# A change to a kernel

A Trainium2 kernel in Tile. Each change is traced through the code before it is run; then its result is given, and at the end why.

## The inputs

From the reference program:

~~~python
D_MODEL = 1024
BATCH = 1
SEQ = 256
DEPTH = 2
CHUNK = 64
N_MIXERS = 2
N_A_LAYERS = (DEPTH + 1) // 2
N_B_LAYERS = DEPTH // 2
EPS = 1e-6
RET_HEADS = 4
RET_QK_DIM = D_MODEL // RET_HEADS
RET_V_DIM = 2 * RET_QK_DIM
RET_V_WIDTH = RET_HEADS * RET_V_DIM
RET_IN_WIDTH = 2 * D_MODEL + 2 * RET_V_WIDTH
ROPE_BASE = 10000.0
SGU_BLOCK = 128
SGU_GROUPS = 8
SGU_FFN = 6 * D_MODEL
SGU_HALF = SGU_FFN // 2
SGU_GROUP_DIM = SGU_HALF // SGU_GROUPS
PEER_HEADS = 8
PEER_NKEYS = 128
PEER_EXPERTS = PEER_NKEYS * PEER_NKEYS
PEER_KEY_DIM = 256
PEER_HALF = PEER_KEY_DIM // 2
PEER_TOPK = 16
PEER_TOKEN_BLOCK = 128
kernel_name = "hybrid_retention_sgu_peer_adaln"
_drawn_inputs = setup_inputs
def setup_inputs(seed: int = 0) -> dict:
    key = jax.random.key(seed)
    ks = jax.random.split(key, 24)
    f32 = jnp.float32
    D = D_MODEL
    def nrm(k, shape, scale):
        return jax.random.normal(k, shape, f32) * scale
    return {
        "x": nrm(ks[0], (BATCH, SEQ, D), 1.0),
        "c": nrm(ks[1], (BATCH, D), 1.0),
        "positions": jnp.broadcast_to(jnp.arange(SEQ, dtype=jnp.int32), (BATCH, SEQ)),
        "norm_mix": 1.0 + nrm(ks[2], (DEPTH, D), 0.05),
        "norm_ffn": 1.0 + nrm(ks[3], (DEPTH, D), 0.05),
        "ada_w": nrm(ks[4], (DEPTH, D, 6 * D), 0.5 * D ** -0.5),
        "ada_b": nrm(ks[5], (DEPTH, 6 * D), 0.02),
        "ret_w_in": nrm(ks[6], (N_A_LAYERS, D, RET_IN_WIDTH), D ** -0.5),
        "ret_w_out": nrm(ks[7], (N_A_LAYERS, RET_V_WIDTH, D), RET_V_WIDTH ** -0.5),
        "sgu_w_in": nrm(ks[8], (N_B_LAYERS, D, SGU_FFN), D ** -0.5),
        "sgu_b_in": nrm(ks[9], (N_B_LAYERS, SGU_FFN), 0.02),
        "sgu_ln_g": 1.0 + nrm(ks[10], (N_B_LAYERS, SGU_HALF), 0.05),
        "sgu_ln_b": nrm(ks[11], (N_B_LAYERS, SGU_HALF), 0.02),
        "sgu_w_s": nrm(ks[12], (N_B_LAYERS, SGU_GROUPS, SGU_BLOCK, SGU_BLOCK), SGU_BLOCK ** -0.5),
        "sgu_b_s": 1.0 + nrm(ks[13], (N_B_LAYERS, SGU_GROUPS, SGU_BLOCK), 0.1),
        "sgu_w_out": nrm(ks[14], (N_B_LAYERS, SGU_HALF, D), SGU_HALF ** -0.5),
        "peer_w_query": nrm(ks[15], (DEPTH, D, PEER_HEADS * PEER_KEY_DIM), D ** -0.5),
        "peer_sub_keys": nrm(ks[16], (DEPTH, PEER_HEADS, 2, PEER_NKEYS, PEER_HALF), PEER_HALF ** -0.5),
        "peer_u": nrm(ks[17], (DEPTH, PEER_EXPERTS, D), D ** -0.5),
        "peer_v": nrm(ks[18], (DEPTH, PEER_EXPERTS, D), 0.5),
        "norm_final": 1.0 + nrm(ks[19], (D,), 0.05),
    }
def setup_inputs(seed=0):
    import zlib
    import numpy as np
    out = dict(_drawn_inputs(seed))
    spreads = {}
    factors = {'sgu_b_in': 5.974, 'sgu_ln_g': 4.818, 'sgu_ln_b': 8.0, 'sgu_b_s': 3.13}
    for name, (base, spread) in spreads.items():
        noise = np.random.default_rng([zlib.crc32(name.encode()), seed]).standard_normal(out[name].shape)
        drawn = base * np.exp(spread * noise) if base else spread * noise
        out[name] = __import__('jax').numpy.asarray(drawn.astype(out[name].dtype))
    for name, factor in factors.items():
        out[name] = (out[name] * factor).astype(out[name].dtype)
    return out
~~~

## The kernel

This version passes the check below. Parts that the changes do not touch are left out, as marked.

~~~python
from collections import deque
from contextlib import ExitStack
from itertools import chain
import numpy as np
import concourse.bass as bass
import concourse.tile as tile
from concourse import mybir
from concourse.masks import make_identity
from concourse._compat import with_exitstack
F32 = mybir.dt.float32
F32R = mybir.dt.float32r
F16 = mybir.dt.float16
I32 = mybir.dt.int32
U32 = mybir.dt.uint32
AF = mybir.ActivationFunctionType
ALU = mybir.AluOpType
AX = mybir.AxisListType
P = 128
T = 256
NTB = 2
D = 1024
DC = 8
EPS = 1e-6
HEADS = 4
DV = 512
HALF = 3072
GRP = 8
GD = HALF // GRP
PH = 8
TOPK = 16
NEG = -3.0e38
# ... lines 32 to 42 stand in the diff
    out = []
    rest = value
    for _ in range(parts):
        e = np.floor(np.log2(abs(rest)))
        q = 2.0 ** (e - bits + 1)
        c = np.floor(rest / q) * q
        out.append(float(c))
# ... lines 50 to 57 stand in the diff
            for dp in range(4):
                yield "ret_vg", n, dp
    for layer in range(2):
        if layer == 0:
            for hd in range(HEADS):
                for which in range(2):
                    for a in range(2):
                        yield "ret_qk", which * 8 + hd * 2 + a
            for hd in range(HEADS):
                yield from vg(hd)
                if hd:
                    for e in range(4):
                        yield "ret_out", hd * 4 - 4 + e
            for e in range(4):
                yield "ret_out", 12 + e
        else:
            for n in list(range(6, 12)) + list(range(6)):
                for dp in range(4):
                    yield "sgu_in", n, dp
            for kc in range(24):
# ... lines 78 to 91 stand in the diff
    PS = bass.MemoryType.PSUM
    cpool = ctx.enter_context(tc.tile_pool(name="const", bufs=1))
    spool = ctx.enter_context(tc.tile_pool(name="stream", bufs=3))
    hpool = ctx.enter_context(tc.tile_pool(name="hpool", bufs=2))
    mpool = ctx.enter_context(tc.tile_pool(name="small", bufs=2))
    dpool = ctx.enter_context(tc.tile_pool(name="spill", bufs=1, space=bass.MemoryType.DRAM))
    acc = ctx.enter_context(tc.tile_pool(name="acc", bufs=1, space=PS))
    work = ctx.enter_context(tc.tile_pool(name="work", bufs=4, space=PS))
    uid = [0]
    def nm(s):
        uid[0] += 1
        return f"{s}{uid[0]}"
    def ps_tile():
        return work.tile([P, 512], F32, tag="w", name=nm("ps"))
    def acc_tiles():
        return [[acc.tile([P, 512], F32, tag=f"a{b}{n}", name=nm("acc")) for n in range(2)]
# ... lines 108 to 123 stand in the diff
    ready = deque()
    def weight(*key):
        while len(ready) <= AHEAD:
# ... lines 127 to 135 stand in the diff
        return w
    def weight_group(keys):
        got = [weight(*keys[0])]
        for key in keys[1:]:
            k, w = ready.popleft()
            assert k == key, (k, key)
            got.append(w)
        return got
    def mm3(ps, ah, al, bh, bl, start, stop, after=()):
        first = nc.tensor.matmul(ps, ah, bh, start=start, stop=False)
        nc.tensor.matmul(ps, ah, bl, start=False, stop=False)
        marks["pe"] = nc.tensor.matmul(ps, al, bh, start=False, stop=stop)
        for mark in after:
            after_mark(first, mark, ORDER)
        return marks["pe"]
    marks = {"pe": None, "gate": None}
    def after_mark(inst, mark, kind=SYNC):
        if mark is not None:
            tc.add_manual_dep(inst.ins, mark.ins.name, kind, reason="pace")
        return inst
    def paced(inst, mark=None):
        return after_mark(inst, mark or marks["gate"])
    ident = cpool.tile([P, P], F32, name="ident")
    make_identity(nc, ident)
    ones = cpool.tile([P, P], F32, name="ones")
    nc.vector.memset(ones, 1.0)
    iota_f = cpool.tile([P, P], F32, name="iota_f")
    nc.gpsimd.iota(iota_f, pattern=[[1, P]], base=0, channel_multiplier=0,
                   allow_small_or_imprecise_dtypes=True)
    iota_h = cpool.tile([P, P, 2], F16, name="iota_h")
    nc.vector.tensor_copy(iota_h, iota_f.unsqueeze(2).to_broadcast([P, P, 2]))
    mhalf = cpool.tile([P, 8], F32, name="mhalf")
    nc.vector.memset(mhalf, -0.5)
    mod = cpool.tile([P, 2, 48], F32, name="mod")
    ada_b = cpool.tile([P, 2, 48], F32, name="ada_b")
    gains = cpool.tile([P, 4, DC], F32, name="gains")
    c_act = cpool.tile([P, DC], F32, name="c_act")
    c_raw = cpool.tile([P, DC], F32, name="c_raw")
    nc.sync.dma_start(c_raw, I["c"])
    nc.gpsimd.dma_start(ada_b, I["ada_b"])
# ... lines 176 to 182 stand in the diff
        o = mpool.tile([P, n], F32, tag="rs_o", name=nm("ro"))
        nc.gpsimd.tensor_tensor(r, v, mhalf[:, :n], op=ALU.pow)
        nc.vector.tensor_tensor(t, r, r, op=ALU.mult)
        nc.vector.tensor_tensor(t, t, v, op=ALU.mult)
        nc.vector.tensor_scalar(t, t, -0.5, 1.5, op0=ALU.mult, op1=ALU.add)
        nc.vector.tensor_tensor(o, r, t, op=ALU.mult)
        return o
    def sq_sum(part, dst):
        junk = mpool.tile([P, 512], F32, tag="htmp", name=nm("junk"))
        return nc.scalar.activation(junk, part, AF.Square, accum_out=dst)
    def rms_rstd(ss, n, width):
        v = mpool.tile([P, 1], F32, tag="v1", name=nm("v"))
        if n == 2:
            nc.vector.tensor_tensor(v, ss[:, 0:1], ss[:, 1:2], op=ALU.add)
            ss = v
        nc.vector.tensor_scalar(v, ss[:, 0:1], 1.0 / width, EPS, op0=ALU.mult, op1=ALU.add)
        return rsqrt(v, 1)
    def ada(layer, ks, pool, tag, wtag, bufs=2):
        for k in ks:
            a = pool.tile([P, 1024], F32, tag=tag, name=nm("ada"))
            for dc in range(DC):
                w = pool.tile([P, 1024], F32, tag=wtag, bufs=bufs, name=nm("adaw"))
                loads.append(nc.sync.dma_start(w, I["ada_w"][layer, k, dc]))
                if dc == 0:
                    op = nc.vector.tensor_scalar(a, w, c_act[:, 0:1], None, op0=ALU.mult)
                else:
                    op = nc.vector.scalar_tensor_tensor(a, w, c_act[:, dc:dc + 1], a,
                                                        op0=ALU.mult, op1=ALU.add)
                paced(op, marks["pe"])
                yield
            s = mpool.tile([P, DC], F32, tag="adas", name=nm("adas"))
            for n in range(2):
                ps = ps_tile().rearrange("p (m k) -> p m k", m=4)
                for m in range(4):
                    nc.tensor.transpose(ps[:, m, :], a[:, (n * 4 + m) * P:(n * 4 + m + 1) * P], ident)
                nc.vector.tensor_reduce(s[:, n * 4:n * 4 + 4], ps, axis=AX.X, op=ALU.add)
            nc.vector.tensor_tensor(mod[:, layer, k * 8:k * 8 + 8], s,
                                    ada_b[:, layer, k * 8:k * 8 + 8], op=ALU.add)
            yield
    def drain(g):
        for _ in g:
            pass
    def norm_to_h(xt, layer, which, update=None):
        sh = mod[:, layer, which * 24:which * 24 + 8]
        sc = mod[:, layer, which * 24 + 8:which * 24 + 16]
        gs = mpool.tile([P, DC], F32, tag="gs", name=nm("gs"))
# ... lines 229 to 255 left out
        pairs = [(b, n) for b in range(NTB) for n in range(2)]
        for b, n in pairs if update is not None else sorted(pairs, key=lambda p: p[1]):
            tb = slice(b * P, (b + 1) * P)
            tmp = mpool.tile([P, 4, P], F32, tag="htmp", name=nm("ht"))
# ... lines 260 to 282 left out
    def gate_rows(layer, k, scale=1.0):
# ... lines 284 to 293 left out
    def residual(b, n, accs, g, xin, xout, pool, tag):
        s = slice(n * 512, (n + 1) * 512)
        tmp = pool.tile([P, 512], F32, tag=tag, bufs=2, name=nm("rtmp"))
        nc.vector.tensor_tensor(tmp, accs[b][n], g[:, s], op=ALU.mult)
        nc.vector.tensor_tensor(xout[:, b, s], xin[b][:, s], tmp, op=ALU.add)
    def out_proj(accs, lh, ll, w, first):
        wh, wl = w
        for b in range(NTB):
            tb = slice(b * P, (b + 1) * P)
            for a, bb in ((lh, wh), (lh, wl), (ll, wh)):
                for n in range(2):
                    marks["pe"] = nc.tensor.matmul(
                        accs[b][n], a[:, tb], bb[:, n * 512:(n + 1) * 512],
                        start=first and a is lh and bb is wh, stop=False)
    def out_group(accs, parts, keys):
        ws = weight_group(keys)
        last = []
        for b in range(NTB):
            tb = slice(b * P, (b + 1) * P)
            before, last = last, []
            for e, ((wh, wl), (lh, ll)) in enumerate(zip(ws, parts)):
                last = []
# ... lines 316 to 319 left out
    def proj_nat(name, n, hh, hl):
        pss = [ps_tile() for _ in range(NTB)]
        for dp in range(4):
            wh, wl = weight(name, n, dp)
# ... lines 324 to 331 left out
    def proj_T(ps, key, hh, hl):
        wh, wl = weight(*key)
# ... lines 334 to 361 left out
        nc.vector.tensor_tensor(ol, ps, f(oh), op=ALU.subtract)
    def retention(xt, pool, filler):
# ... lines 364 to 379 left out
                ta = pool.tile([P, 2, T], F32, tag="ra", bufs=2, name=nm("ra"))
                tb = pool.tile([P, 2, T], F32, tag="rb", bufs=2, name=nm("rb"))
# ... lines 382 to 446 left out
        accs = acc_tiles()
# ... lines 448 to 469 left out
        drain(filler)
        project(HEADS - 1, *yt)
        return accs, grow
    def sgu(xt, pool, update):
# ... lines 474 to 484 left out
        def rows(name, n, first=False):
            t = pool.tile([P, 512], F32, tag=name, bufs=1, name=nm(name))
            src = I[name][:, n * 512:(n + 1) * 512].to_broadcast([P, 512])
# ... lines 488 to 521 left out
        for n in range(6):
# ... lines 523 to 525 left out
            for b in range(NTB):
                v = vr[:, b, s]
                nc.vector.tensor_scalar(v, v, mus[b][:, 0:1], rs[b], op0=ALU.subtract, op1=ALU.mult)
                nc.gpsimd.tensor_tensor(v, v, gr, op=ALU.mult)
                nc.gpsimd.tensor_tensor(v, v, br, op=ALU.add)
                nc.scalar.copy(vh[:, b, s], v)
                nc.vector.tensor_tensor(vl[:, b, s], v, f(vh[:, b, s]), op=ALU.subtract)
        accs = acc_tiles()
        filler = ada(1, (4, 3), hpool, "hl", "hh")
        def spatial(g):
            s = slice(g * GD, (g + 1) * GD)
            for b in range(NTB):
                ps = ps_tile()[:, :GD]
                mm3(ps, wsh[:, g, :], wsl[:, g, :], vh[:, b, s], vl[:, b, s], True, True)
                nc.vector.scalar_tensor_tensor(u[:, b, s], ps, bs[:, g:g + 1], u[:, b, s],
                                               op0=ALU.add, op1=ALU.mult)
        def turn(g):
            ph = pool.tile([P, 3, T], F32R, tag="ph", bufs=2, name=nm("ph"))
            pl = pool.tile([P, 3, T], F32R, tag="pl", bufs=2, name=nm("pl"))
            for b in range(NTB):
                pt = ps_tile()
# ... lines 547 to 549 left out
                bs_ = slice(b * P, (b + 1) * P)
# ... lines 551 to 556 left out
        nxt = turn(0)
        for g in range(GRP):
            if g + 2 < GRP:
                spatial(g + 2)
            cur, nxt = nxt, turn(g + 1) if g + 1 < GRP else None
            keys = [("sgu_out", g * 3 + e) for e in range(3)]
            if g == GRP - 1:
                drain(filler)
                out_group(accs, cur, keys)
            else:
                for e in range(3):
                    out_proj(accs, *cur[e], weight(*keys[e]), g == 0 and e == 0)
                    next(filler, None)
        return accs, grow
# ... lines 571 to 583 stand in the diff
        best = rp.tile([P, NTB, PH, TOPK], F32, tag="best", bufs=1, name=nm("best"))
        def query(h):
            q = rp.tile([P, 2, T], F32, tag="q", name=nm("q"))
            keys = rp.tile([P, 2, P], F32, tag="keys", name=nm("keys"))
            nc.sync.dma_start(keys, I["keys"][layer, h])
            ps = ps_tile().rearrange("p (a t) -> p a t", a=2)
            for a in range(2):
                proj_T(ps[:, a, :], ("peer_q", layer, h * 2 + a), hh, hl)
            nc.scalar.copy(q, ps)
            return q, keys
        def score(q, keys):
            pk = ps_tile().rearrange("p (b a k) -> p b a k", b=NTB, a=2)
            for b in range(NTB):
                for a in range(2):
                    nc.tensor.matmul(pk[:, b, a, :], q[:, a, b * P:(b + 1) * P], keys[:, a, :],
                                     start=True, stop=True)
            s = rp.tile([P, NTB, 2, P], F32, tag="s", bufs=PH, name=nm("s"))
            nc.scalar.copy(s, pk)
# ... lines 602 to 608 left out
        def route(h, s):
            top = rp.tile([P, NTB, 2, TOPK], F32, tag="top", name=nm("top"))
            ti = rp.tile([P, NTB, 2, TOPK], U32, tag="ti", name=nm("ti"))
            tif = rp.tile([P, NTB, 2, TOPK], F32, tag="tif", name=nm("tif"))
            for b in range(NTB):
                for a in range(2):
                    top16(s[:, b, a, :], top[:, b, a, :], ti[:, b, a, :])
                    yield
            nc.vector.tensor_copy(tif, ti)
            cand = rp.tile([P, NTB, TOPK, TOPK], F32, tag="cand", name=nm("cand"))
            nc.vector.tensor_tensor(
                cand,
                top[:, :, 0, :].unsqueeze(3).to_broadcast([P, NTB, TOPK, TOPK]),
                top[:, :, 1, :].unsqueeze(2).to_broadcast([P, NTB, TOPK, TOPK]),
                op=ALU.add)
            pos = rp.tile([P, NTB, TOPK], U32, tag="pos", name=nm("pos"))
            for b in range(NTB):
                top16(cand[:, b].rearrange("p a b -> p (a b)"), best[:, b, h, :], pos[:, b, :])
                yield
            pa = rp.tile([P, 2, NTB, TOPK], U32, tag="pa", name=nm("pa"))
# ... lines 629 to 632 left out
            for a in range(2):
                eq = rp.tile([P, NTB, TOPK, TOPK], F32, tag="eq", name=nm("eq"))
                paced(nc.vector.tensor_tensor(
                    eq,
                    pf[:, a].unsqueeze(3).to_broadcast([P, NTB, TOPK, TOPK]),
                    iota_f[:, :TOPK].unsqueeze(1).unsqueeze(1).to_broadcast([P, NTB, TOPK, TOPK]),
                    op=ALU.is_equal))
                nc.gpsimd.tensor_tensor(
                    eq, eq,
                    tif[:, :, a, :].unsqueeze(2).to_broadcast([P, NTB, TOPK, TOPK]),
                    op=ALU.mult)
                nc.vector.tensor_reduce(sel[a][:, :, h, :], eq, axis=AX.X, op=ALU.add)
                yield
        def gates():
            g = rp.tile([P, NTB, PH, TOPK], F32, tag="gate", bufs=1, name=nm("gate"))
            z = rp.tile([P, NTB, PH], F32, tag="z", bufs=1, name=nm("z"))
            for b in range(NTB):
                nc.vector.tensor_tensor(g[:, b], best[:, b],
                                        best[:, b, :, 0:1].to_broadcast([P, PH, TOPK]),
                                        op=ALU.subtract)
            nc.scalar.activation(g, g, AF.Exp)
            yield
            for b in range(NTB):
                nc.vector.tensor_reduce(z[:, b], g[:, b], axis=AX.X, op=ALU.add)
            nc.vector.tensor_scalar(z, z, 1.0 / GSCALE, None, op0=ALU.mult)
            nc.vector.reciprocal(z, z)
            for b in range(NTB):
                nc.vector.tensor_tensor(g[:, b], g[:, b],
                                        z[:, b].unsqueeze(2).to_broadcast([P, PH, TOPK]),
                                        op=ALU.mult)
            yield
            for which, src in enumerate((sel[0], sel[1], g)):
                ps = ps_tile()
                for b in range(NTB):
                    nc.tensor.transpose(ps[:, b * P:(b + 1) * P],
                                        src[:, b].rearrange("p h k -> p (h k)"), ident)
                nc.vector.tensor_copy(half[:, which, :], ps[:, :T])
                if which == 1:
                    nc.vector.tensor_copy(jT, ps[:, :T])
                elif which == 2:
                    nc.vector.tensor_tensor(gH[:, 1, :], ps[:, :T], gH[:, 0, :], op=ALU.subtract)
                yield
        def u_pair(ip, dst, between=None):
            ps = ps_tile().rearrange("p (a t) -> p a t", a=2)
            for a in range(2):
                proj_T(ps[:, a, :], ("peer_u", layer, ip * 2 + a), hh, hl)
# ... lines 679 to 684 stand in the diff
                yield from route(h, scores[h])
            yield from gates()
# ... lines 687 to 702 stand in the diff
            while k >= 2 and emitted < todo * (k - 1) // slots:
                next(gen, None)
                emitted += 1
# ... lines 706 to 716 stand in the diff
                src[:, t0:t0 + 4].rearrange("p (q e) -> p q e", e=2).unsqueeze(2)
                .to_broadcast([P, 2, P, 2]),
                op=ALU.is_equal)
        def gather(t0):
            oo = op.tile([P, 2, 2, P, 2], F16, tag="rb", bufs=3, name=nm("oo"))
            oj, oi = oo[:, 0], oo[:, 1]
            og = op.tile([P, 2, 2, P, 2], F16, tag="ra", name=nm("og"))
            if t0 // 4 * 5 % 16 < OJ:
                for k in range(4):
                    nc.scalar.activation(oj[:, k // 2, :, k % 2], iota_f, AF.Abs,
                                         bias=jT[:, t0 + k:t0 + k + 1], scale=-1.0)
                nc.scalar.activation(oj, oj, AF.Relu, bias=1.0, scale=-1.0)
            else:
                onehot(oj, jH, t0)
            onehot(oi, iH, t0)
            ps = acc.tile([P, 512], F32, tag=f"a{t0 // 8 % 2}{t0 // 4 % 2}",
                          name=nm("gps")).rearrange("p (t i) -> p t i", t=4)
            for q in range(2):
                t = t0 + 2 * q
                nc.vector.tensor_tensor(
                    og[:, q], oi[:, q].unsqueeze(1).to_broadcast([P, 2, P, 2]),
                    gH[:, :, t:t + 2].unsqueeze(2).to_broadcast([P, 2, P, 2]), op=ALU.mult)
                for k in range(2):
                    for e in range(2):
                        nc.tensor.matmul(ps[:, 2 * q + k, :], oj[:, q, :, k], og[:, q, e, :, k],
                                         start=e == 0, stop=e == 1)
# ... lines 743 to 752 stand in the diff
            step[0] += 1
            while emitted[0] < min(64, 64 * step[0] // (2 * nsp - LAG)):
                gather(next(quads))
# ... lines 756 to 813 stand in the diff
        for b in range(NTB):
            xb = hpool.tile([P, D], F32, tag="hh", name=nm("xin"))
            nc.gpsimd.dma_start(xb, x_dram[:, b])
            xin.append(xb)
        gstack.close()
        return accs, grow, xin
    xstack = ExitStack()
    xp = xstack.enter_context(tc.tile_pool(name="x0", bufs=1))
    x = xp.tile([P, NTB, D], F32, tag="x", name="x0")
    with tc.tile_pool(name="start", bufs=1) as pool:
        first = ada(0, (1, 0), pool, "ada", "adaw", 12)
        for _ in range(6):
            next(first)
        nc.sync.dma_start(x, I["x"])
        drain(first)
    update = None
    for layer in range(2):
        with tc.tile_pool(name=f"mixer{layer}", bufs=1) as pool:
            if layer == 0:
                accs, grow = retention(x, pool, ada(0, (2, 4, 3), pool, "ada", "adaw", 2))
            else:
                accs, grow = sgu(x, pool, update)
            xs = [x[:, 0], x[:, 1]]
            tag = "zt" if layer else "rt"
            hh, hl = norm_to_h(x, layer, 1,
                               lambda b, n: residual(b, n, accs, grow, xs, x, pool, tag))
        accs, grow, xin = peer(layer, x, hh, hl, xstack)
        xstack = ExitStack()
        xp = xstack.enter_context(tc.tile_pool(name=f"x{layer + 1}", bufs=1))
        x = xp.tile([P, NTB, D], F32, tag="x", name=nm("x"))
        def update(b, n, accs=accs, grow=grow, xin=xin, x=x, xp=xp):
            residual(b, n, accs, grow, xin, x, xp, "rtmp")
    fin = xp.tile([P, D], F32, name="fin")
    nc.gpsimd.dma_start(fin, I["norm_final"].to_broadcast([P, D]))
    for b in range(NTB):
        ss = mpool.tile([P, 2], F32, tag="ss", name=nm("ss"))
# ... lines 850 to 852 left out
        r = rms_rstd(ss, 2, D)
        for n in range(2):
            s = slice(n * 512, (n + 1) * 512)
            nc.vector.scalar_tensor_tensor(x[:, b, s], x[:, b, s], r, fin[:, s],
                                           op0=ALU.mult, op1=ALU.mult)
            nc.sync.dma_start(out[:, b, s], x[:, b, s])
    xstack.close()
def layouts(inputs):
    g = {k: np.ascontiguousarray(v) for k, v in inputs.items()}
    def cols(a):
        return a.reshape(a.shape[:-1] + (DC, P))
    def stationary(w):
        d, n = w.shape
        return w.reshape(DC, P, n // P, P).transpose(2, 1, 0, 3)
    def moving(w):
        d, n = w.shape
        return w.reshape(4, 2, P, n // 512, 512).transpose(3, 0, 2, 1, 4)
    f32 = np.float32
    r = {}
    r["x"] = g["x"].reshape(NTB, P, D).transpose(1, 0, 2)
    r["c"] = g["c"].reshape(DC, P).T
    r["positions"] = g["positions"].reshape(1, T)
    r["ada_w"] = g["ada_w"].reshape(2, DC, P, 6, 1024).transpose(0, 3, 1, 2, 4)
    r["ada_b"] = g["ada_b"].reshape(2, 48, P).transpose(2, 0, 1)
    r["gains"] = np.concatenate([cols(g["norm_mix"]), cols(g["norm_ffn"])], 0).transpose(2, 0, 1)
    w = g["ret_w_in"][0]
    r["ret_qk"] = stationary(w[:, :2048])
    r["ret_vg"] = moving(w[:, 2048:])
    r["ret_out"] = g["ret_w_out"][0].reshape(16, P, D)
    r["sgu_in"] = moving(g["sgu_w_in"][0])
    r["sgu_bin"] = g["sgu_b_in"].reshape(1, 2 * HALF)
    r["sgu_lng"] = g["sgu_ln_g"].reshape(1, HALF)
    r["sgu_lnb"] = g["sgu_ln_b"].reshape(1, HALF)
    r["sgu_ws"] = g["sgu_w_s"][0].transpose(2, 0, 1)
    r["sgu_bs"] = g["sgu_b_s"][0].T
    r["sgu_out"] = g["sgu_w_out"][0].reshape(24, P, D)
# ... lines 889 to 895 stand in the diff
    lg = np.log(f32(1.0) - f32(2.0) ** (f32(-5.0) - np.arange(HEADS, dtype=f32))).astype(np.float64)
    pos = np.arange(T)
    dist = np.abs(pos[:, None] - pos[None, :])
    seen = (pos[:, None] // 64) <= (pos[None, :] // 64)
    dec = np.exp(lg[:, None, None] * dist[None]) * seen[None] / 16.0
    r["decay"] = dec.reshape(HEADS, NTB, P, T).transpose(2, 0, 1, 3).astype(f32)
    flat = {"ret_qk": (16, P, 1024), "ret_vg": (8, 4, P, 1024), "sgu_in": (12, 4, P, 1024),
            "peer_q": (2, 16, P, 1024), "peer_u": (2, P, P, 1024)}
    return {k: np.ascontiguousarray(v).reshape(flat.get(k, v.shape)) for k, v in r.items()}
def kernel(**inputs):
    import concourse.bacc as bacc
    from concourse.bass_utils import run_bass_kernel_spmd
    arrays = layouts(inputs)
    nc = bacc.Bacc("TRN2", target_bir_lowering=False, num_devices=1)
    I = {k: nc.dram_tensor("in_" + k, v.shape, mybir.dt.from_np(v.dtype), kind="ExternalInput").ap()
         for k, v in arrays.items()}
    out = nc.dram_tensor("out", (P, NTB, D), F32, kind="ExternalOutput").ap()
    with tile.TileContext(nc, schedule_with_timeline_sim=True) as tc:
        trunk(tc, I, out)
    r = run_bass_kernel_spmd(nc, [{"in_" + k: v for k, v in arrays.items()}], core_ids=[0])
    y = r.results[0]["out"]
    return np.ascontiguousarray(y.transpose(1, 0, 2)).reshape(1, T, D)
~~~

## The check

Each version is built for the chip and then run in the instruction-level simulator with its race detector on. The run must end, and the outputs must be finite and agree with the reference within bounds. A version can fail by a data race, a semaphore race, a deadlock, NaN or inf, wrong values, a read of memory that it has not written, or a refusal by the build. The simulator fills memory that was never written with NaN and refuses most reads of bytes that still belong to an earlier tile. Tile gives a tile its slot at its first write; tiles of one tag take their slots in the order in which the code first writes them, while other ready work may be reordered; a deadlock over slots is found when the kernel is built.

## Change 1, to the kernel above

~~~diff
--- before.py
+++ after.py
@@ -32,11 +32,16 @@
 MAGIC = 12582912.0
 TWO_PI = 2.0 * np.pi
 GSCALE = 16384.0
-N0 = 72
+N0 = 32
+NR = 72
+NG = P - N0
 OJ = 8
 LAG = 4
-N1 = 128
 AHEAD = 2
+CAP = (23, 38, 23)
+NC = sum(CAP)
+BASE = (0, CAP[0], CAP[0] + CAP[1])
+FIRST = 12
 SYNC = mybir.DependencyInfo(mybir.DependencyClass.Sync, mybir.DependencyReason.DATA)
 ORDER = mybir.DependencyInfo(mybir.DependencyClass.NoSync, mybir.DependencyReason.SCHED_ONLY)
 def split_const(value, bits, parts):
@@ -50,8 +55,22 @@
         rest -= c
     return out
 def peer_v_order():
-    n0, n1 = N0 // 2, N1 // 2
-    return list(range(n0)) + list(range(n0, n1)) + list(range(n1, P // 2))
+    nat = [("n", ip) for ip in range(N0 // 2)]
+    both = [("b", c) for c in range(CAP[1] // 2)]
+    one = [("x", c) for c in range(CAP[0])]
+    rest, last = nat[FIRST:], both.pop()
+    mixed = []
+    n = max(len(both), len(one))
+    for k in range(n):
+        for group in (both, one, rest):
+            mixed += group[len(group) * k // n:len(group) * (k + 1) // n]
+    return nat[:FIRST] + mixed + [last]
+def unit_weights(layer, kind, c):
+    if kind == "n":
+        return [("peer_v", layer, c * 2 + a) for a in range(2)]
+    if kind == "b":
+        return [("peer_g", layer, BASE[1] + c * 2 + a) for a in range(2)]
+    return [("peer_g", layer, BASE[0] + c), ("peer_g", layer, BASE[2] + c)]
 def weight_order():
     def vg(hd):
         for n in (hd, HEADS + hd):
@@ -78,14 +97,10 @@
                 yield "sgu_out", kc
         for m in range(16):
             yield "peer_q", layer, m
-        for i in range(N1):
+        for i in range(P):
             yield "peer_u", layer, i
-        for ip in peer_v_order():
-            if ip * 2 >= N1:
-                for a in range(2):
-                    yield "peer_u", layer, ip * 2 + a
-            for a in range(2):
-                yield "peer_v", layer, ip * 2 + a
+        for unit in peer_v_order():
+            yield from unit_weights(layer, *unit)
 @with_exitstack
 def trunk(ctx: ExitStack, tc: tile.TileContext, I, out):
     nc = tc.nc
@@ -108,16 +123,25 @@
                 for b in range(NTB)]
     def f(ap):
         return ap.bitcast(F32)
-    def split_load(src):
-        raw = spool.tile([P, 1024], F32, tag="raw", name=nm("raw"))
+    def split_load(src, index=None):
         after = edge.popleft() if edge else (None, None, None)
-        after_mark(nc.sync.dma_start(raw, src), after[2])
+        if index is not None:
+            raw = listed["pool"].tile([P, 1024], F32, tag="vraw", bufs=5, name=nm("vraw"))
+            row_gather(raw, I["peer_v"], index)
+        else:
+            raw = spool.tile([P, 1024], F32, tag="raw", name=nm("raw"))
+            after_mark(nc.sync.dma_start(raw, src), after[2])
         hi = spool.tile([P, 1024], F32R, tag="hi", name=nm("hi"))
         lo = spool.tile([P, 1024], F32R, tag="lo", name=nm("lo"))
         after_mark(nc.scalar.copy(hi, raw), after[0], ORDER)
         after_mark(nc.vector.tensor_tensor(lo, raw, f(hi), op=ALU.subtract), after[1],
                    ORDER)
         return hi, lo
+    def row_gather(dst, table, index):
+        nc.gpsimd.indirect_dma_start(
+            out=dst, out_offset=None, in_=table,
+            in_offset=bass.IndirectOffsetOnAxis(ap=index, axis=0))
+    listed = {}
     edge = deque()
     loads = deque(maxlen=3)
     plan = weight_order()
@@ -127,9 +151,15 @@
             k = next(plan, None)
             if k is None:
                 break
+            if k[0] == "peer_g":
+                ready.append((k, split_load(None, listed["v"][:, k[2]:k[2] + 1])))
+                continue
             src = I[k[0]]
-            for j in k[1:]:
-                src = src[j]
+            if k[0] == "peer_v":
+                src = src[bass.ds((k[1] * P + k[2]) * P, P)]
+            else:
+                for j in k[1:]:
+                    src = src[j]
             ready.append((k, split_load(src)))
         k, w = ready.popleft()
         assert k == key, (k, key)
@@ -176,7 +206,22 @@
     nc.gpsimd.dma_start(gains, I["gains"])
     nc.scalar.activation(c_act, c_raw, AF.Silu)
     x_dram = dpool.tile([P, NTB, D], F32, name="x_dram")
-    a_dram = dpool.tile([P, max(N1 - N0, 2), T], F32, name="a_dram")
+    ag_dram = [dpool.tile([(NG + 1) * P, 2 * T], F32, name=f"ag_dram{n}") for n in range(2)]
+    zero = mpool.tile([P, 512], F32, tag="htmp", name="zero")
+    nc.vector.memset(zero, 0.0)
+    for ag in ag_dram:
+        nc.gpsimd.dma_start(ag[:P, :], zero)
+    pidx = cpool.tile([P, 1], F32, name="pidx")
+    nc.gpsimd.iota(pidx, pattern=[[0, 1]], base=0, channel_multiplier=1,
+                   allow_small_or_imprecise_dtypes=True)
+    below = cpool.tile([P, P], F16, name="below")
+    nc.vector.tensor_scalar(below, iota_f, pidx, None, op0=ALU.is_gt)
+    cols_h = cpool.tile([P, P, 2], F16, name="cols_h")
+    nc.vector.tensor_scalar(cols_h, iota_h, 1.0, None, op0=ALU.add)
+    rows_h = cpool.tile([P, NG], F16, name="rows_h")
+    nc.vector.tensor_copy(rows_h, cols_h[:, :NG, 0])
+    ones_h = cpool.tile([P, 2], F16, name="ones_h")
+    nc.vector.memset(ones_h, 1.0)
     def rsqrt(v, n):
         r = mpool.tile([P, n], F32, tag="rs_r", name=nm("rs"))
         t = mpool.tile([P, n], F32, tag="rs_t", name=nm("rt"))
@@ -571,13 +616,16 @@
     def peer(layer, xt, hh, hl, xstack):
         nc.scalar.dma_start(x_dram, xt)
         xstack.close()
-        n0, n1 = N0, N1
+        n0 = N0
         gstack = ExitStack()
+        ag = ag_dram[layer]
+        cells = ag.rearrange("(i j) (b g t) -> j i b g t", j=P, b=NTB, g=2)
         apool = gstack.enter_context(tc.tile_pool(name=f"apool{layer}", bufs=1))
         A = apool.tile([P, n0, T], F32, name=nm("A"))
         jT = apool.tile([P, T], F32, name=nm("jT"))
         half = apool.tile([P, 4, T], F16, name=nm("half"))
         iH, jH, gH = half[:, 0, :], half[:, 1, :], half[:, 2:4, :]
+        ap = gstack.enter_context(tc.tile_pool(name=f"spilled{layer}", bufs=2))
         rstack = ExitStack()
         rp = rstack.enter_context(tc.tile_pool(name=f"route{layer}", bufs=2))
         sel = [rp.tile([P, NTB, PH, TOPK], F32, tag=f"sel{p}", bufs=1, name=nm("sel")) for p in range(2)]
@@ -679,6 +727,15 @@
                 if a == 0 and between is not None:
                     between()
             nc.scalar.activation(dst, ps, AF.Gelu_apprx_tanh)
+        def u_rows(ip, between=None):
+            if ip * 2 < n0:
+                u_pair(ip, A[:, ip * 2:ip * 2 + 2, :], between)
+                return
+            tmp = ap.tile([P, 2, T], F32, tag="at", name=nm("at"))
+            u_pair(ip, tmp, between)
+            i1 = ip * 2 - n0 + 1
+            for b in range(NTB):
+                nc.gpsimd.dma_start(cells[:, i1:i1 + 2, b, 0, :], tmp[:, :, b * P:(b + 1) * P])
         scores = [None] * PH
         def all_routes():
             for h in range(PH):
@@ -687,16 +744,15 @@
         gen = all_routes()
         todo = PH * 8 + 5
         emitted = 0
-        slots = PH - 2 + n0 // 2
+        slots = PH - 2 + NR // 2
         q = None
-        for k in range(PH + n0 // 2):
+        for k in range(PH + NR // 2):
             marks["gate"] = marks["pe"]
             prev = q
             if k < PH:
                 q = query(k)
             else:
-                ip = k - PH
-                u_pair(ip, A[:, ip * 2:ip * 2 + 2, :])
+                u_rows(k - PH)
                 q = None
             if prev is not None:
                 scores[k - 1] = score(*prev)
@@ -706,11 +762,11 @@
         drain(gen)
         marks["gate"] = None
         rstack.close()
-        ng = P - n0
-        if ng:
-            G = gstack.enter_context(tc.tile_pool(name=f"gpool{layer}", bufs=1)).tile(
-                [P, ng, T], F32, name=nm("G"))
         op = gstack.enter_context(tc.tile_pool(name=f"onehot{layer}", bufs=2))
+        flags = op.tile([P, NTB, NG], F32, tag="flags", bufs=1, name=nm("flags"))
+        gpool = ExitStack()
+        G = [gpool.enter_context(tc.tile_pool(name=f"g{b}pool{layer}", bufs=1))
+             .tile([P, NG, P], F32, name=nm("G")) for b in range(NTB)]
         def onehot(dst, src, t0):
             nc.vector.tensor_tensor(
                 dst, iota_h.unsqueeze(1).to_broadcast([P, 2, P, 2]),
@@ -743,10 +799,15 @@
             pi = ps.rearrange("p t i -> p i t")
             av = A[:, :, t0:t0 + 4]
             nc.vector.tensor_tensor(av, pi[:, :n0, :], av, op=ALU.mult)
-            if ng:
-                nc.scalar.copy(G[:, :, t0:t0 + 4], pi[:, n0:, :])
+            b, tt = t0 // P, t0 % P
+            nc.scalar.copy(G[b][:, :, tt:tt + 4], pi[:, n0:, :])
+            if tt == P - 4:
+                for c in range(0, NG, 24):
+                    nc.vector.tensor_reduce(flags[:, b, c:c + 24], G[b][:, c:c + 24, :],
+                                            axis=AX.X, op=ALU.max)
+                    nc.scalar.dma_start(cells[:, 1 + c:25 + c, b, 1, :], G[b][:, c:c + 24, :])
         quads = iter(range(0, T, 4))
-        nsp = (n1 - n0) // 2
+        nsp = (P - NR) // 2
         emitted = [0]
         step = [0]
         def gathers():
@@ -756,58 +817,215 @@
                 emitted[0] += 1
         for sp in range(nsp):
             gathers()
-            tmp = op.tile([P, 2, T], F32, tag="at", bufs=3, name=nm("at"))
-            u_pair(n0 // 2 + sp, tmp, gathers)
-            nc.gpsimd.dma_start(a_dram[:, sp * 2:sp * 2 + 2, :], tmp)
+            u_rows(NR // 2 + sp, gathers)
         for t0 in quads:
             gather(t0)
+        gpool.close()
+        lp = gstack.enter_context(tc.tile_pool(name=f"lists{layer}", bufs=1))
+        vp = gstack.enter_context(tc.tile_pool(name=f"vpool{layer}", bufs=3))
+        listed["pool"] = vp
+        def numbers(masks, caps, bases, pool, ps):
+            n = len(caps)
+            scan = pool.tile([P, n, NG], F32, tag="scan", name=nm("scan"))
+            for c in range(n):
+                nc.vector.tensor_tensor_scan(scan[:, c], ones[:, :NG], masks[:, c], 0.0,
+                                             op0=ALU.mult, op1=ALU.add)
+            sums = pool.tile([P, n], F16, tag="sums", name=nm("sums"))
+            nc.vector.tensor_copy(sums, scan[:, :, NG - 1])
+            nc.tensor.matmul(ps[:, :n], below, sums, start=True, stop=True)
+            off = pool.tile([P, n], F32, tag="off", name=nm("off"))
+            nc.vector.tensor_copy(off, ps[:, :n])
+            place = pool.tile([P, NG], F32, tag="place", name=nm("place"))
+            left = pool.tile([P, NG], F32, tag="left", name=nm("left")) if n > 1 else None
+            keep = pool.tile([P, NG], F32, tag="keep", name=nm("keep"))
+            for c in range(n):
+                pos = scan[:, c]
+                nc.vector.tensor_scalar(pos, pos, off[:, c:c + 1], -1.0, op0=ALU.add, op1=ALU.add)
+                nc.vector.scalar_tensor_tensor(keep, pos, float(caps[c] * P), masks[:, c],
+                                               op0=ALU.is_lt, op1=ALU.mult)
+                dst = place if c == 0 else pos
+                nc.vector.scalar_tensor_tensor(dst, pos, float((bases[c] + 1) * P), keep,
+                                               op0=ALU.add, op1=ALU.mult)
+                if c:
+                    nc.vector.tensor_tensor(place, place, pos, op=ALU.add)
+                if n == 1:
+                    continue
+                d2 = left if c == 0 else keep
+                nc.vector.tensor_tensor(d2, masks[:, c], keep, op=ALU.subtract)
+                if c:
+                    nc.vector.tensor_tensor(left, left, keep, op=ALU.add)
+            return place, left
+        def lists(place, ncol, pool, ps):
+            ip = pool.tile([P, NG], U32, tag="ip", name=nm("ip"))
+            iq = pool.tile([P, 2, NG], U32, tag="iq", name=nm("iq"))
+            ih = pool.tile([P, 2, NG], F16, tag="ih", name=nm("ih"))
+            nc.vector.tensor_copy(ip, place)
+            nc.vector.tensor_scalar(iq[:, 0], ip, 127, None, op0=ALU.bitwise_and)
+            nc.vector.tensor_scalar(iq[:, 1], ip, 7, None, op0=ALU.logical_shift_right)
+            nc.vector.tensor_copy(ih, iq)
+            yield
+            ps = ps[:, :2 * ncol].rearrange("p (v c) -> p v c", v=2)
+            def pairs(row, width):
+                return row.rearrange("p (q e) -> p q e", e=2).unsqueeze(2) \
+                    .to_broadcast([P, 4, width, 2])
+            for i in range(0, NG, 8):
+                pm = pool.tile([P, 4, P, 2], F16, tag="pm", bufs=2, name=nm("pm"))
+                nc.vector.tensor_tensor(pm, iota_h.unsqueeze(1).to_broadcast([P, 4, P, 2]),
+                                        pairs(ih[:, 0, i:i + 8], P), op=ALU.is_equal)
+                cm = pool.tile([P, 4, 2, ncol, 2], F16, tag="cm", bufs=2, name=nm("cm"))
+                eq = pool.tile([P, 4, ncol, 2], F16, tag="eq", bufs=1, name=nm("eq"))
+                nc.vector.tensor_tensor(
+                    eq, cols_h[:, :ncol].unsqueeze(1).to_broadcast([P, 4, ncol, 2]),
+                    pairs(ih[:, 1, i:i + 8], ncol), op=ALU.is_equal)
+                nc.vector.tensor_tensor(cm[:, :, 0], eq, pairs(rows_h[:, i:i + 8], ncol),
+                                        op=ALU.mult)
+                nc.scalar.mul(cm[:, :, 1], eq, pidx)
+                for k in range(8):
+                    nc.tensor.matmul(ps, pm[:, k // 2, :, k % 2], cm[:, k // 2, :, :, k % 2],
+                                     start=i + k == 0, stop=i + k == NG - 1)
+                yield
+            row = pool.tile([P, ncol], F32, tag="row", name=nm("row"))
+            nc.vector.tensor_copy(row, ps[:, 1])
+            nc.vector.scalar_tensor_tensor(row, ps[:, 0], float(P), row, op0=ALU.mult, op1=ALU.add)
+            v = pool.tile([P, ncol], I32, tag="vi", name=nm("vi"))
+            nc.vector.tensor_scalar(v, row, float((layer * P + n0 - 1) * P), None, op0=ALU.add)
+            yield row, v
+        def sort_rows():
+            nc.vector.tensor_scalar(flags, flags, 0.0, None, op0=ALU.is_gt)
+            masks = lp.tile([P, 3, NG], F32, name=nm("masks"))
+            nc.vector.tensor_tensor(masks[:, 1], flags[:, 0], flags[:, 1], op=ALU.mult)
+            nc.vector.tensor_tensor(masks[:, 0], flags[:, 0], masks[:, 1], op=ALU.subtract)
+            nc.vector.tensor_tensor(masks[:, 2], flags[:, 1], masks[:, 1], op=ALU.subtract)
+            yield
+            place, left = numbers(masks, CAP, BASE, lp, ps_tile())
+            yield
+            for got in lists(place, NC, lp, ps_tile()):
+                yield
+            row, listed["v"] = got
+            agi = lp.tile([P, NC], I32, name=nm("agi"))
+            one, two, three = (slice(BASE[c], BASE[c] + CAP[c]) for c in range(3))
+            nc.vector.tensor_scalar(agi[:, one], row[:, one], 2.0, None, op0=ALU.mult)
+            nc.vector.tensor_copy(agi[:, two], row[:, two])
+            nc.vector.tensor_scalar(agi[:, three], row[:, three], 2.0, 1.0,
+                                    op0=ALU.mult, op1=ALU.add)
+            listed["ag"] = agi
+            yield
+            listed["left"] = left
+            count = lp.tile([P, 1], F32, name=nm("count"))
+            nc.vector.tensor_reduce(count, left, axis=AX.X, op=ALU.add)
+            ch = lp.tile([P, 1], F16, name=nm("ch"))
+            nc.vector.tensor_copy(ch, count)
+            ps = ps_tile()
+            nc.tensor.matmul(ps[:1, :2], ch, ones_h, start=True, stop=True)
+            ci = lp.tile([1, 2], I32, name=nm("ci"))
+            nc.vector.tensor_copy(ci, ps[:1, :2])
+            listed["count"] = ci
+            yield
         accs = acc_tiles()
         if layer == 0:
             adag = chain(ada(0, (5,), hpool, "hl", "hh"), ada(1, (1, 0, 2), hpool, "hl", "hh"))
         else:
             adag = ada(1, (5,), hpool, "hl", "hh")
         order = peer_v_order()
-        spilled = {}
+        fetched = {}
         grow = None
-        def reload(ip):
-            if n0 <= ip * 2 < n1:
-                tmp = op.tile([P, 2, T], F32, tag="at", bufs=3, name=nm("at"))
-                nc.gpsimd.dma_start(tmp, a_dram[:, ip * 2 - n0:ip * 2 - n0 + 2, :])
-                spilled[ip] = tmp
-        def gated(ip):
-            if ip * 2 < n0:
-                w = A[:, ip * 2:ip * 2 + 2, :]
-            else:
-                if ip * 2 < n1:
-                    w = spilled.pop(ip)
-                else:
-                    w = op.tile([P, 2, T], F32, tag="at", bufs=3, name=nm("at"))
-                    u_pair(ip, w)
-                nc.gpsimd.tensor_tensor(w, w, G[:, ip * 2 - n0:ip * 2 - n0 + 2, :], op=ALU.mult)
-            wh = op.tile([P, 2, T], F32R, tag="ra", name=nm("wh"))
-            wl = op.tile([P, 2, T], F32R, tag="rb", bufs=3, name=nm("wl"))
+        halves = ag.rearrange("r (b c) -> (r b) c", b=NTB)
+        def fetch(unit):
+            kind, c = unit
+            if kind == "n":
+                return
+            wide = 2 * T if kind == "b" else T
+            cell = vp.tile([P, 2, wide], F32, tag="cell" + kind, name=nm("cell"))
+            cs = (BASE[1] + 2 * c, BASE[1] + 2 * c + 1) if kind == "b" else (BASE[0] + c, BASE[2] + c)
+            for a in range(2):
+                row_gather(cell[:, a], ag if kind == "b" else halves,
+                           listed["ag"][:, cs[a]:cs[a] + 1])
+            fetched[unit] = cell
+        def split_unit(w, n):
+            wh = op.tile([P, 2, T], F32R, tag="ra", name=nm("wh"))[:, :, :n]
+            wl = op.tile([P, 2, T], F32R, tag="rb", bufs=3, name=nm("wl"))[:, :, :n]
             nc.scalar.copy(wh, w)
             nc.vector.tensor_tensor(wl, w, f(wh), op=ALU.subtract)
             return wh, wl
-        for ip in order[:2]:
-            reload(ip)
+        def gated(unit):
+            kind, c = unit
+            if kind == "n":
+                return split_unit(A[:, c * 2:c * 2 + 2, :], T)
+            cell = fetched.pop(unit)
+            w = ap.tile([P, 2, T], F32, tag="at", name=nm("at"))
+            if kind == "b":
+                for b in range(NTB):
+                    nc.gpsimd.tensor_tensor(w[:, :, b * P:(b + 1) * P],
+                                            cell[:, :, b * T:b * T + P],
+                                            cell[:, :, b * T + P:(b + 1) * T], op=ALU.mult)
+                return split_unit(w, T)
+            w = w[:, :, :P]
+            nc.gpsimd.tensor_tensor(w, cell[:, :, :P], cell[:, :, P:], op=ALU.mult)
+            return split_unit(w, P)
+        def half_proj(b, lh, ll, w):
+            wh, wl = w
+            for a, bb in ((lh, wh), (lh, wl), (ll, wh)):
+                for n in range(2):
+                    marks["pe"] = nc.tensor.matmul(accs[b][n], a, bb[:, n * 512:(n + 1) * 512],
+                                                   start=False, stop=False)
+        def leftovers(pa, pb):
+            with tc.tile_pool(name=f"rest{layer}", bufs=1) as pool:
+                place, _ = numbers(listed["left"].unsqueeze(1), (NG,), (0,), pool, pa)
+                for got in lists(place, NG, pool, pb):
+                    pass
+                row, v = got
+                agi = pool.tile([P, NG], I32, name=nm("agr"))
+                nc.vector.tensor_copy(agi, row)
+                def new(name, shape, dt=F32):
+                    return pool.tile(shape, dt, tag=name, name=nm(name))
+                for c in range(NG):
+                    cell = new("rcell", [P, 2 * T])
+                    row_gather(cell, ag, agi[:, c:c + 1])
+                    raw, hi, lo = (new("rraw", [P, D]), new("rhi", [P, D], F32R),
+                                   new("rlo", [P, D], F32R))
+                    row_gather(raw, I["peer_v"], v[:, c:c + 1])
+                    nc.scalar.copy(hi, raw)
+                    nc.vector.tensor_tensor(lo, raw, f(hi), op=ALU.subtract)
+                    w, wh, wl = new("rw", [P, T]), new("rwh", [P, T], F32R), new("rwl", [P, T], F32R)
+                    for b in range(NTB):
+                        nc.gpsimd.tensor_tensor(w[:, b * P:(b + 1) * P], cell[:, b * T:b * T + P],
+                                                cell[:, b * T + P:(b + 1) * T], op=ALU.mult)
+                    nc.scalar.copy(wh, w)
+                    nc.vector.tensor_tensor(wl, w, f(wh), op=ALU.subtract)
+                    out_proj(accs, wh, wl, (hi, lo), False)
+        sorter = sort_rows()
         nxt = gated(order[0])
-        for pos, ip in enumerate(order):
+        nstep = -(-18 // (FIRST - 2))
+        for pos, unit in enumerate(order):
             wh, wl = nxt
+            kind, c = unit
+            if pos < FIRST - 2:
+                for _ in range(nstep):
+                    next(sorter, None)
+            if pos == FIRST - 3:
+                drain(sorter)
+            last = pos == len(order) - 1
+            if last:
+                spare = ps_tile(), ps_tile()
+                with tc.If(nc.values_load(listed["count"][:1, :1], min_val=0, max_val=NG * P) > 0):
+                    leftovers(*spare)
             if pos + 1 < len(order):
                 if pos + 2 < len(order):
-                    reload(order[pos + 2])
+                    fetch(order[pos + 2])
                 nxt = gated(order[pos + 1])
-            keys = [("peer_v", layer, ip * 2 + a) for a in range(2)]
-            if pos == len(order) - 1:
+            keys = unit_weights(layer, kind, c)
+            if last:
                 out_group(accs, [(wh[:, a, :], wl[:, a, :]) for a in range(2)], keys)
+            elif kind == "x":
+                for a in range(2):
+                    half_proj(a, wh[:, a, :], wl[:, a, :], weight(*keys[a]))
             else:
                 for a in range(2):
                     out_proj(accs, wh[:, a, :], wl[:, a, :], weight(*keys[a]),
                              pos == 0 and a == 0)
-            if 2 <= pos < 2 + n0 // 2:
+            if pos >= 2:
                 next(adag, None)
-            if pos == 58:
+            if pos == len(order) - 6:
                 drain(adag)
                 grow = gate_rows(layer, 5, 1.0 / GSCALE)
         xin = []
@@ -889,7 +1107,7 @@
     r["peer_q"] = np.stack([stationary(g["peer_w_query"][i]) for i in range(2)])
     r["keys"] = g["peer_sub_keys"].transpose(0, 1, 4, 2, 3)
     r["peer_u"] = g["peer_u"].reshape(2, P, P, DC, P).transpose(0, 1, 4, 3, 2)
-    r["peer_v"] = g["peer_v"].reshape(2, P, P, D)
+    r["peer_v"] = g["peer_v"].reshape(2 * P * P, D)
     r["norm_final"] = g["norm_final"].reshape(1, D)
     half = f32(P)
     r["invf"] = (f32(1.0) / (f32(10000.0) ** (np.arange(P, dtype=f32) / half))).reshape(P, 1)
~~~

### Trace

1. The diff, hunk by hunk.
   - Constants: N0 72→32, NR=72, NG=96, CAP (23,38,23), NC=84, BASE (0,23,61), FIRST=12.
   - `peer_v_order`, `unit_weights` and `weight_order` now yield units "n", "b" and "x".
   - `split_load` gains an indexed form: tag `vraw` (5 slots) and `row_gather`. `weight` handles `peer_g` and slices a flat `peer_v`.
   - Set-up: two DRAM tiles `ag_dram` [97*128, 512], with 128 zero rows, plus small constants.
   - `peer`: A is 32 wide, a `spilled` pool holds `at` (2 slots), and `u_rows` sends cells to DRAM.
   - G becomes two [P,96,128] tiles; `flags` is new.
   - `gather` copies into G, reduces it and stores it.
   - The main hunk adds `numbers`, `lists`, `sort_rows`, `fetch`, `half_proj`, and `leftovers` under `tc.If`, and rewrites `gated`.
   - `peer_v` is flattened to [32768, 1024].

2. Unit order. `nat` has 16 units, `both` 19 with one popped, `one` 23, `rest` 4. The order has 12+18+23+4+1=58 units. The slices at k=22 end at 18, 23 and 4, so none is dropped. The plan and the loop call the same function, so `assert k == key` sees equal sequences.

3. Is every DRAM cell written before a gather? The first loop gives `u_rows` ip 0..35. The second has nsp=(128-72)//2=28 trips, ip 36..63. From ip=16, `i1 = ip * 2 - n0 + 1` is 1; at ip=63 it is 95, covering 95 and 96. The G halves go out at tt=124 for each b, chunks c=0,24,48,72, rows `1 + c:25 + c`, the last being 73..96. Rows with i=0 come from `nc.gpsimd.dma_start(ag[:P, :], zero)`. All 97 blocks are filled. Each layer has its own `ag`, a Tile DRAM tile, and the gathers name it or a view of it, so Tile derives the waits across the gpsimd, scalar and indirect DMAs. This matters because the Trainium skill's DMA page states that two DMAs are not ordered even on one queue.

4. The layout: "(b g t)" puts a at columns b*256..+127 and g in the next 128. `halves` has rows 2r+b, each a|g. `gated` for "b" multiplies `b * T:b * T + P` by `b * T + P:(b + 1) * T`; "x" multiplies `:P` by `P:`. Both match.

5. The numbering. `below[p,m]` is 1 for m>p, so the matmul gives an exclusive prefix over partitions. The scan is inclusive in the row, and `-1.0` makes pos start at 0. For the first "one" cell, place = 0+(0+1)*128 = 128: low bits 0, high bits 1, matching `cols_h` column 0, which holds 1. An unmarked cell has place 0 and high bits 0, which match no column. The greatest place is below 85*128=10880, exact in F32; both parts fit F16 exactly.

6. Could overflow beyond a cap lose experts? pos ≥ cap*128 gives keep 0, and `d2 = masks - keep` records it in `left`. For c=1 `pos` is altered in the scan tile only after keep is formed, and `keep` is reused only after `place` has its product. Nothing is lost.

7. `lists`: ps[:,0] accumulates i+1 and ps[:,1] j, over 96 matmuls, start at i+k=0 and stop at 95. One place holds at most one cell, so each sum has one term. row=(i+1)*128+j is the `ag` row; v=row+(layer*128+31)*128 is expert row (layer*128+32+i)*128+j. The maximum for layer 1 is 32767, in bounds. Empty slots have row 0, which reads zeros, and v=31*128 or 159*128, valid finite weights. The products are zero, not NaN. For "x" the indices are 2*row and 2*row+1; empty ones give 0 and 1, both zero.

8. Is `listed["v"]` set before the first gathered weight? `nstep` is 2, and at pos=9 `drain(sorter)` finishes it. Units 0..11 use 24 keys. Weight fetch keeps three entries, so key 24 is requested when key 22 is popped, at pos=11. `fetch(order[12])` runs at pos=10, after `listed["ag"]` exists. `listed["pool"]` is set in each layer before this. At layer 0's end, the later keys are `sgu_in` through `spool`, so no closed pool is used.

9. Slots. Cells are fetched two units ahead and consumed one ahead, so at most two of a tag wait, with three slots. `ra`: wh is 2*256*4=2048 bytes, the size of `og`; the current and next unit fill two slots. `at` lives until the split and has two. `vraw` frees after the copy and subtract. In PSUM, `lists` holds one of four `w` banks while ada takes another in passing; the four acc banks plus four work banks are eight. No cycle appears.

10. Space. The old A plus G was 72+56=128 KiB; the new is 32+96=128 KiB. `at` falls from three 2 KiB slots to two, saving 2048 bytes. Added are `flags` (768) and constants 256+512+192+4+4 = 968, 1736 in all, below the saving before padding. The total with the unprinted pools cannot be formed. After `gpool.close()`, 96 KiB frees; `vp` takes 20+12+6=38 KiB, and `lp` and `rest` a few tens more. The reuse of G's bytes waits on its readers, the DMAs and reduces, through Tile's releases.

11. Accumulation. `accs` gets start for all four banks at pos 0, a 0, kind "n". `half_proj` uses start=False, into one b: one M=128 stationary. Could it overwrite? The Trainium skill's PSUM page says a matmul without first_mm adds where the bit is set; the bits are set by pos 0 on the whole bank, and no later start touches those four banks before the end. The sorter's start matmuls go to `w` banks. The last unit is "b", so `out_group` closes both blocks.

12. The If. `spare` tiles are taken outside but first written inside; two of four banks are enough. `leftovers` uses its own pool and accs with first False, before the last group. Sequence inside: 96 columns, each tag with one slot, written, read, rewritten, so a chain without a cycle. `listed["count"]` is an I32 tile written by the sorter. After the block `marks["pe"]` may name an instruction inside it. Does something depend on it then? adag is drained at pos 52; the deciding lines of `out_group` are left out, but later projections set the mark again before sgu's filler.

13. Operand legality. gpsimd takes only SBUF operands in the new multiplies; PSUM is read by vector and scalar. `scalar.mul` with `pidx` is a per-partition scale. Bitwise and shift act on U32. The gathers are issued on gpsimd, the indirect engine. F32R outputs come from copies and subtracts. `flags` are positive where gates are, and the omitted cells have zero gate.

14. Weighing: no printed line gives a failure. The riskiest new access is the indirect read of `ag` after writes from two queues, closed by its being one Tile DRAM tile per layer with every row written in step 3. The runtime If is the remaining uncertainty. The forecast is a pass.

Verdict before the run: it passes the check (chance of passing: 75 in 100).

### Result

The version passed the check. It also gave the right result on a Trainium2 chip.

## Why change 1 passed

A near version deadlocked:

~~~text
DeadlockException: Deadlock detected!
Tile raw2809_15199 (needed by I-15200, InstDMACopy from kernel.py::133) is waiting for a slot of tag 'raw' of pool 'stream' (bufs=3); all of that tag's slots are held by raw2759_15005, raw2803_15175, raw2806_15181.
Tile pm2048_11842 (needed by I-11820, BassTileConditionalBlock from kernel.py::1010) is waiting for a slot of tag 'ra' of pool 'onehot0' (bufs=2); only 1 of that tag's slots is held (by wh2030_11762), but this control-flow block can't start until as many are free as its body uses.
If the tiles on a line above must be live at the same time, raise bufs= for their tag or give some of them another tag.
[cut]
~~~

From that version to this one (the hunks that bear on the fault; 4 others are left out):

~~~diff
--- before.py
+++ after.py
@@ -866,14 +865,14 @@
             nc.vector.tensor_copy(ih, iq)
             yield
-            ps = ps_tile()[:, :2 * ncol].rearrange("p (v c) -> p v c", v=2)
+            ps = ps[:, :2 * ncol].rearrange("p (v c) -> p v c", v=2)
             def pairs(row, width):
                 return row.rearrange("p (q e) -> p q e", e=2).unsqueeze(2) \
                     .to_broadcast([P, 4, width, 2])
             for i in range(0, NG, 8):
-                pm = op.tile([P, 4, P, 2], F16, tag="ra", name=nm("pm"))
+                pm = pool.tile([P, 4, P, 2], F16, tag="pm", bufs=2, name=nm("pm"))
                 nc.vector.tensor_tensor(pm, iota_h.unsqueeze(1).to_broadcast([P, 4, P, 2]),
                                         pairs(ih[:, 0, i:i + 8], P), op=ALU.is_equal)
-                cm = lp.tile([P, 4, 2, ncol, 2], F16, tag="cm", bufs=2, name=nm("cm"))
-                eq = lp.tile([P, 4, ncol, 2], F16, tag="eq", bufs=1, name=nm("eq"))
+                cm = pool.tile([P, 4, 2, ncol, 2], F16, tag="cm", bufs=2, name=nm("cm"))
+                eq = pool.tile([P, 4, ncol, 2], F16, tag="eq", bufs=1, name=nm("eq"))
                 nc.vector.tensor_tensor(
                     eq, cols_h[:, :ncol].unsqueeze(1).to_broadcast([P, 4, ncol, 2]),
@@ -970,29 +969,29 @@
                     marks["pe"] = nc.tensor.matmul(accs[b][n], a, bb[:, n * 512:(n + 1) * 512],
                                                    start=False, stop=False)
-        def leftovers():
-            place, _ = numbers(listed["left"].unsqueeze(1), (NG,), (0,))
-            for got in lists(place, NG):
-                pass
-            row, v = got
-            agi = lp.tile([P, NG], I32, name=nm("agr"))
-            nc.vector.tensor_copy(agi, row)
-            for c in range(NG):
-                cell = vp.tile([P, 2, 2 * T], F32, tag="cellb", name=nm("cell"))[:, 0]
-                row_gather(cell, ag, agi[:, c:c + 1])
-                raw = vp.tile([P, 1024], F32, tag="vraw", bufs=5, name=nm("vraw"))
-                row_gather(raw, I["peer_v"], v[:, c:c + 1])
-                hi = spool.tile([P, 1024], F32R, tag="hi", name=nm("hi"))
-                lo = spool.tile([P, 1024], F32R, tag="lo", name=nm("lo"))
-                nc.scalar.copy(hi, raw)
-                nc.vector.tensor_tensor(lo, raw, f(hi), op=ALU.subtract)
-                w = ap.tile([P, 2, T], F32, tag="at", name=nm("at"))[:, 0]
-                for b in range(NTB):
-                    nc.gpsimd.tensor_tensor(w[:, b * P:(b + 1) * P], cell[:, b * T:b * T + P],
-                                            cell[:, b * T + P:(b + 1) * T], op=ALU.mult)
-                wh = op.tile([P, 2, T], F32R, tag="ra", name=nm("wh"))[:, 0]
-                wl = op.tile([P, 2, T], F32R, tag="rb", bufs=3, name=nm("wl"))[:, 0]
-                nc.scalar.copy(wh, w)
-                nc.vector.tensor_tensor(wl, w, f(wh), op=ALU.subtract)
-                out_proj(accs, wh, wl, (hi, lo), False)
+        def leftovers(pa, pb):
+            with tc.tile_pool(name=f"rest{layer}", bufs=1) as pool:
+                place, _ = numbers(listed["left"].unsqueeze(1), (NG,), (0,), pool, pa)
+                for got in lists(place, NG, pool, pb):
+                    pass
+                row, v = got
+                agi = pool.tile([P, NG], I32, name=nm("agr"))
+                nc.vector.tensor_copy(agi, row)
+                def new(name, shape, dt=F32):
+                    return pool.tile(shape, dt, tag=name, name=nm(name))
+                for c in range(NG):
+                    cell = new("rcell", [P, 2 * T])
+                    row_gather(cell, ag, agi[:, c:c + 1])
+                    raw, hi, lo = (new("rraw", [P, D]), new("rhi", [P, D], F32R),
+                                   new("rlo", [P, D], F32R))
+                    row_gather(raw, I["peer_v"], v[:, c:c + 1])
+                    nc.scalar.copy(hi, raw)
+                    nc.vector.tensor_tensor(lo, raw, f(hi), op=ALU.subtract)
+                    w, wh, wl = new("rw", [P, T]), new("rwh", [P, T], F32R), new("rwl", [P, T], F32R)
+                    for b in range(NTB):
+                        nc.gpsimd.tensor_tensor(w[:, b * P:(b + 1) * P], cell[:, b * T:b * T + P],
+                                                cell[:, b * T + P:(b + 1) * T], op=ALU.mult)
+                    nc.scalar.copy(wh, w)
+                    nc.vector.tensor_tensor(wl, w, f(wh), op=ALU.subtract)
+                    out_proj(accs, wh, wl, (hi, lo), False)
         sorter = sort_rows()
         nxt = gated(order[0])
@@ -1008,6 +1007,7 @@
             last = pos == len(order) - 1
             if last:
+                spare = ps_tile(), ps_tile()
                 with tc.If(nc.values_load(listed["count"][:1, :1], min_val=0, max_val=NG * P) > 0):
-                    leftovers()
+                    leftovers(*spare)
             if pos + 1 < len(order):
                 if pos + 2 < len(order):
~~~

The place most easily broken is the conditional block at the last unit. The message states the rule: a control-flow block "can't start until as many are free as its body uses". The near version's body took slots of tags that the surrounding pipeline keeps busy: `ra` and `rb` of `onehot`, `at`, `vraw`, `cellb`, `hi` and `lo`, and a `ps_tile()` in `lists`; `numbers`, called without a PSUM tile, likely took another, but its hunk is left out. Its `pm` used tag `ra` of two slots. At the last unit `nxt` already holds one `ra` slot through `wh`, and that wh is still to be read by `out_group`, after the block. The message shows exactly this: the block waits for `ra`, with one slot held by wh2030_11762. The `raw` line, three slots held, is likely the stream of later weights stuck behind the same stop.

Here `with tc.tile_pool(name=f"rest{layer}", bufs=1) as pool:` gives the body its own tags, `pm` with `bufs=2` among them, so no slot held across the block is wanted inside it. The two PSUM tiles come from `spare = ps_tile(), ps_tile()`, created before the block though first written inside it. The gathers inside still read `ag` and `I["peer_v"]`, and `out_proj` still adds into `accs`.

The trace in hindsight. The forecast was right. Step 12 decided it: "`leftovers` uses its own pool". It did not state the block's rule on free slots, nor that wh of the last unit is held over the block, so the main risk is closed only in part. Step 10's sum is right: A and G trade evenly, and 768 + 968, with `pidx` and `ones_h` at 4 bytes each inside the 968, make 1736, below the 2048 saved. Step 6 is false in "altered in the scan tile only after keep is formed": the offset and `-1.0` are added to `pos` in place before keep. Only the overwrite by the place value comes after keep, so its conclusion stands. Step 5's "greatest place is below 85*128=10880" fits the sorter only; in `leftovers` the cap is 96 columns, so below 97*128=12416, still exact in F32. The pass settles the space doubt and the doubt about `marks["pe"]` after the block. Step 12 leaned on left-out lines of `out_group`.

To carry over. When a change puts work inside a Tile conditional, compare each tag the body takes with the slots of that tag held by tiles still to be used after the block; before it starts, the block needs as many slots of that tag free as its body newly takes tiles, but at most the tag's `bufs`.
